# A change to a kernel

A Trainium2 kernel in Tile. Each change is traced through the code before it is run; then its result is given, and at the end why.

## The inputs

From the reference program:

~~~python
D_MODEL = 1024
BATCH = 1
SEQ = 512
DEPTH = 2
N_MIXERS = 2
NORM_EPS = 1e-6
D_RNN = 128 * round(4 * D_MODEL / (3 * 128))
LRU_BLOCKS = 16
LRU_BLOCK = D_RNN // LRU_BLOCKS
LRU_C = 8.0
CONV_WIDTH = 4
FOX_HEADS = 16
FOX_HEAD_DIM = D_MODEL // FOX_HEADS
QUERY_BLOCK = 128
PEER_HEADS = 8
PEER_KEYS = 128
PEER_EXPERTS = PEER_KEYS * PEER_KEYS
PEER_TOPK = 16
PEER_QDIM = 256
PEER_HALF = PEER_QDIM // 2
TOKEN_CHUNK = 128
kernel_name = 'hybrid_rglru_fox_peer_adaln'
~~~

The reference program's inputs, by name, type and shape:

~~~text
x: float32 [1, 512, 1024]
c: float32 [1, 1024]
l0_mix_norm_g: float32 [1024]
l0_mix_mod_w: float32 [1024, 3072]
l0_mix_mod_b: float32 [3072]
l0_lru_in_w: float32 [1024, 2816]
l0_lru_conv_w: float32 [4, 1408]
l0_lru_conv_b: float32 [1408]
l0_lru_ra_w: float32 [16, 88, 88]
l0_lru_ra_b: float32 [1408]
l0_lru_ri_w: float32 [16, 88, 88]
l0_lru_ri_b: float32 [1408]
l0_lru_lambda: float32 [1408]
l0_lru_out_w: float32 [1408, 1024]
l0_ffn_norm_g: float32 [1024]
l0_ffn_mod_w: float32 [1024, 3072]
l0_ffn_mod_b: float32 [3072]
l0_peer_q_w: float32 [1024, 2048]
l0_peer_subkey1: float32 [8, 128, 128]
l0_peer_subkey2: float32 [8, 128, 128]
l0_peer_u: float32 [16384, 1024]
l0_peer_v: float32 [16384, 1024]
l1_mix_norm_g: float32 [1024]
l1_mix_mod_w: float32 [1024, 3072]
l1_mix_mod_b: float32 [3072]
l1_fox_in_w: float32 [1024, 4112]
l1_fox_f_b: float32 [16]
l1_fox_q_norm_g: float32 [64]
l1_fox_k_norm_g: float32 [64]
l1_fox_out_w: float32 [1024, 1024]
l1_ffn_norm_g: float32 [1024]
l1_ffn_mod_w: float32 [1024, 3072]
l1_ffn_mod_b: float32 [3072]
l1_peer_q_w: float32 [1024, 2048]
l1_peer_subkey1: float32 [8, 128, 128]
l1_peer_subkey2: float32 [8, 128, 128]
l1_peer_u: float32 [16384, 1024]
l1_peer_v: float32 [16384, 1024]
~~~

## The kernel

This version passes the check below. Parts that the changes do not touch are left out, as marked.

~~~python
import itertools
import concourse.bass as bass
import concourse.tile as tile
from concourse import mybir
F32 = mybir.dt.float32
F32R = mybir.dt.float32r
BF = mybir.dt.bfloat16
F16 = mybir.dt.float16
I32 = mybir.dt.int32
U32 = mybir.dt.uint32
AF = mybir.ActivationFunctionType
OP = mybir.AluOpType
AX = mybir.AxisListType
PSUM = bass.MemoryType.PSUM
S = 512
D = 1024
TC = S // 128
KD = D // 128
DR = 1408
NR = DR // 128
EPS = 1e-6
FH = 16
FE = 64
NU = 2
LATE = 2
PH = 8
PK = 128
TOPK = 16
ROWN = [TOPK // (i + 1) for i in range(TOPK)]
ROWO = [sum(ROWN[:i]) for i in range(TOPK)]
NCAND = sum(ROWN)
NEG = -3.0e38
NFIRST = 68
XT = 32
EARLY = (4, 0, 0, 2, 0, 2, 2, 2)
NEARLY = sum(EARLY)
PUMP = (4.15, 1.35)
QROWS = 6
LAG = 2
AHEAD = 6
RX = 20
RS = 1.6
GP = ((54.4 + 1.3 * RX) * RS + 119.7 + 1.35 * (XT - RX)) / (NFIRST - 13)
GSCALE = 32768.0
M1 = 6
RING = 8
MB = 2
LP = 1.55
AT = 4
LAGR = 5
LAGP = 2
LAGS = 1
SQL = 4
PACE = 2.15
class Ctx:
    pass
def pool(tc, **kw):
    return tc.tile_pool(reuse_waits="tile", **kw)
def padded(pool, n, shape, dtype, **kw):
    size = 1
    for x in shape[1:]:
        size *= x
    t = pool.tile([shape[0], n + size], dtype, **kw)[:, n:]
    return t if len(shape) == 2 else t.rearrange("p (a b c) -> p a b c", b=shape[2], c=shape[3])
def bcast_rows(ap, n, length):
    return bass.AP(tensor=ap.tensor, offset=ap.offset, ap=[[0, n], [1, length]])
def setup(tc, ctx, g, x, c, out):
    nc = tc.nc
    g.tc, g.nc = tc, nc
    g.const = ctx.enter_context(pool(tc, name="const", bufs=1))
    g.hp = ctx.enter_context(pool(tc, name="hp", bufs=1))
    g.wraw = ctx.enter_context(pool(tc, name="wraw", bufs=2))
    g.wsp = ctx.enter_context(pool(tc, name="wsp", bufs=4))
    g.rows = ctx.enter_context(pool(tc, name="rows", bufs=1))
    g.small = ctx.enter_context(pool(tc, name="small", bufs=2))
    g.work = ctx.enter_context(pool(tc, name="work", bufs=2))
    g.dram = ctx.enter_context(pool(tc, name="dram", bufs=1, space=bass.MemoryType.DRAM))
    g.sc = g.const.tile([128, D], F32, name="sc")
    nc.sync.dma_start(g.sc, bcast_rows(c, 128, D))
    nc.scalar.activation(g.sc, g.sc, AF.Silu)
    xs = [g.dram.tile([S, D], F32, name=f"xs{i}") for i in range(3)]
    g.outs = [x[0], *xs, out[0]]
    g.xdram = x[0]
    ji = offsets(g, g.work)
    g.ident = g.const.tile([128, 128], F32, name="ident")
    nc.vector.tensor_scalar(g.ident, ji, 0.0, None, op0=OP.is_equal)
    g.identr = g.const.tile([128, 128], F32R, name="identr")
    nc.vector.tensor_copy(g.identr, g.ident)
    g.mhalf = g.const.tile([128, 1], F32, name="mhalf")
    nc.vector.memset(g.mhalf, -0.5)
    g.spare = g.const.tile([128, 48], F32, name="spare")
    g.order = range(TC)
    g.nw = None
def offsets(g, pool):
    ji = pool.tile([128, 128], I32, name="ji", tag="ji", bufs=1)
    g.nc.gpsimd.iota(ji, pattern=[[1, 128]], base=0, channel_multiplier=-1)
    return ji
def load_x(g, queue):
    for _ in x_loads(g, queue):
        pass
    g.nguard = pool(g.tc, name="nw", bufs=TC, side="right")
    g.nw = g.nguard.__enter__()
    g.rown = {}
def x_loads(g, queue):
    g.xguard = pool(g.tc, name="xp", bufs=1, side="right")
    xp = g.xguard.__enter__()
    g.X = []
    g.xnext = g.outs.pop(0)
    for t in range(TC):
        xt = xp.tile([128, D], F32, name=f"x{t}")
        queue.dma_start(xt, g.xdram[t * 128:(t + 1) * 128, :])
        g.X.append(xt)
        yield
def store_x(g, t, half=None):
    ds = slice(0, D) if half is None else slice(half * 512, half * 512 + 512)
    g.tc.keep_in_program_order(g.nc.scalar.dma_start(g.xnext[t * 128:(t + 1) * 128, ds], g.X[t][:, ds]))
def drop_x(g):
    if g.nw:
        g.nguard.__exit__(None, None, None)
        g.nw = None
    g.xguard.__exit__(None, None, None)
    g.xdram = g.xnext
class Stream:
    def __init__(self, g, items, ahead=3):
        self.g, self.ahead = g, ahead
        self.blocks = [(i, b) for i in items for b in range(i[2])]
        self.raw, self.parts = None, []
        self.n = self.loads = 0
        self.third = None
        self.on_pool = False
        self.next = None
        self.spare = None
        self.hold = None
        self.pin = lambda x: x
        self.folded = None
    def fetch(self):
        (src, shape, n), b = next(x for x in self.blocks[len(self.parts):] if x[1] == 0)
        self.loads += 1
        raw, bufs = self.g.wraw, 2
        if self.third and self.loads % 3 == 0:
            raw, bufs = self.third[self.loads // 3 % len(self.third)], 1
        self.next = raw.tile([128, n, *shape], F32, name="wraw", tag="wraw", bufs=bufs)
        self.g.nc.sync.dma_start(self.next, src)
    def fill(self, last):
        g, nc = self.g, self.g.nc
        last = min(last, len(self.blocks) - 1)
        while len(self.parts) <= last:
            (src, shape, n), b = self.blocks[len(self.parts)]
            if b == 0:
                if self.next is None:
                    self.fetch()
                self.raw, self.next = self.next, None
            raw = self.raw[:, b]
            sp = self.spare or g.wsp
            hi = sp.tile([128, *shape], F32R, name="whi", tag="whi")
            if src is self.folded:
                self.pin(nc.scalar.activation(hi, raw, AF.Copy))
                c = slice(32, 32 + FH)
                self.pin(nc.vector.tensor_sub(hi[:, :, c], raw[:, :, c], hi[:, :, :FH]))
                self.parts.append((hi,))
                continue
            lo = sp.tile([128, *shape], F32R, name="wlo", tag="wlo")
            self.pin(nc.scalar.activation(hi, raw, AF.Copy))
            if self.hold is None:
                self.pin((nc.gpsimd if self.on_pool else nc.vector).tensor_sub(lo, raw, hi))
            else:
                self.hold.append((lo, raw, hi))
            self.parts.append((hi, lo))
# ... lines 169 to 177 left out
def mod_gen(g, pool, mwT, sub, rows, bufs=2, pin=True, queue=None, ring=None, unit=1.2):
# ... lines 179 to 186 left out
    for k, r in enumerate(rows):
# ... lines 188 to 192 left out
        if KD <= r < 2 * KD:
            nc.vector.tensor_scalar(dot, dot, sub.b[:, r:r + 1], 1.0, op0=OP.add, op1=OP.add)
# ... lines 195 to 197 left out
        if k + bufs < len(rows):
            got.append(load(rows[k + bufs]))
        yield unit
def mod_pool(g, pool, mwT, sub, rows, bufs):
    nc = g.nc
    V, A, P = nc.vector, nc.scalar, nc.gpsimd
    pin = g.tc.keep_in_program_order
    if any(KD <= r < 2 * KD for r in rows):
        bg = pool.tile([128, KD], F32, name="mbg", tag="mbg", bufs=1)
        V.scalar_tensor_tensor(bg, sub.b[:, KD:2 * KD], 1.0, sub.g, op0=OP.add, op1=OP.mult)
    def summed(r, wf):
        dot = pool.tile([128, 1], F32, name="qdot", tag="qdot", bufs=4)
        pin(A.activation(wf, wf, AF.Copy, accum_out=dot))
# ... lines 211 to 221 left out
    for k, r in enumerate(rows):
        wf = got.pop(0)
        pin(P.tensor_tensor(wf, wf, g.sc, op=OP.mult))
        late.append((r, wf))
        if len(late) > LAG:
            summed(*late.pop(0))
        if k + bufs - LAG < len(rows):
            got.append(load(rows[k + bufs - LAG]))
# ... lines 230 to 237 left out
    line = g.dram.tile([KD, 128], F32, name="line", tag="line", bufs=2)
    ps = psum.tile([128, S], F32, name="pacc", tag="acc")
# ... lines 240 to 244 left out
def natural(g, psum, h, tokens, out, half, tag="tp", bufs=1):
    ps = psum.tile([128, 4, 128], F32, name="nat", tag=tag, bufs=bufs)
    for k in range(4):
        for i, part in enumerate(h):
# ... lines 249 to 251 left out
def split(g, hi, lo, raw, eng=None):
    g.nc.scalar.activation(hi, raw, AF.Copy)
    (eng or g.nc.vector).tensor_sub(lo, raw, hi)
def norm_first(g, mwT, sub):
    tc, nc = g.tc, g.nc
    V, A, T = nc.vector, nc.scalar, nc.tensor
# ... lines 258 to 262 left out
    with pool(tc, name="mw0", bufs=10) as mw, pool(tc, name="nw", bufs=2) as nw, \
# ... lines 264 to 287 left out
        V.scalar_tensor_tensor(bg, sub.b[:, KD:2 * KD], 1.0, sub.g, op0=OP.add, op1=OP.mult)
# ... lines 289 to 308 left out
        for t in g.order:
# ... lines 310 to 312 left out
            if t < 2:
                columns.append(dot((0, KD + 1)[t]))
        columns.pop(0)()
        w, ps, hold = [], [], []
        def high(b):
            g.stream.spare, g.stream.hold, g.stream.pin = nw if b < 2 else None, hold, pin
            w.append(g.stream.take(0))
            g.stream.spare, g.stream.hold, g.stream.pin = None, None, lambda x: x
        def products(s):
            for b in range(min(s + 1, m)):
                if s == b:
                    ps.append(g.lps.tile([128, S], F32, name="pacc", tag="acc"))
# ... lines 325 to 333 left out
        for k in range(KD):
# ... lines 335 to 339 left out
            if k + 1 < KD:
                if k:
                    columns.append(dot(KD + k + 1))
                columns.append(dot(k + 1))
# ... lines 344 to 355 left out
def normed_rows(g, nw, t, bufs=3):
    nc = g.nc
    V, A = nc.vector, nc.scalar
    X = g.X[t]
    xn = nw.tile([128, D], F32, name="xn", tag="xn", bufs=bufs)
    ss = nw.tile([128, 2], F32, name="ss", tag="ss")
    half = [slice(i * D // 2, (i + 1) * D // 2) for i in range(2)]
    for i in range(2):
        A.activation(xn[:, half[i]], X[:, half[i]], AF.Square, scale=D ** -0.5, accum_out=ss[:, i:i + 1])
    ms = nw.tile([128, 1], F32, name="ms", tag="ms")
    V.tensor_scalar(ms, ss[:, 0:1], ss[:, 1:2], EPS, op0=OP.add, op1=OP.add)
# ... lines 367 to 371 left out
def squares(g, t, i):
    if t not in g.rown:
        g.rown[t] = [g.nw.tile([128, n], F32, name=name, tag=name)
                     for n, name in ((D, "xn"), (2, "ss"), (1, "ms"), (1, "rs"))]
    xn, ss = g.rown[t][:2]
    half = slice(i * D // 2, (i + 1) * D // 2)
    g.tc.keep_in_program_order(g.nc.scalar.activation(xn[:, half], g.X[t][:, half], AF.Square, scale=D ** -0.5,
                                                      accum_out=ss[:, i:i + 1]))
def root(g, t):
    _, ss, ms, rs = g.rown[t]
    pin = g.tc.keep_in_program_order
    pin(g.nc.vector.tensor_scalar(ms, ss[:, 0:1], ss[:, 1:2], EPS, op0=OP.add, op1=OP.add))
# ... lines 384 to 389 left out
def norm(g, cols, ffn):
    tc, nc = g.tc, g.nc
    V, A, T = nc.vector, nc.scalar, nc.tensor
# ... lines 393 to 395 left out
    with pool(tc, name="hw", bufs=2) as nw, pool(tc, name="nps1", bufs=1, space=PSUM) as psum:
# ... lines 397 to 412 left out
        with pool(tc, name="nps0", bufs=1, space=PSUM) as psum0:
# ... lines 414 to 420 left out
            for i in range(int(ffn), 2):
                squares(g, last, i)
            root(g, last)
# ... lines 424 to 443 left out
def proj_early(g, psum, h, m, n=S, between=None):
# ... lines 445 to 447 left out
    ps = [psum.tile([128, S], F32, name="pacc", tag="acc")[:, :n] for _ in range(m)]
# ... lines 449 to 457 left out
def proj_t(g, psum, h, n=S, bank=None, pin=lambda x: x):
    nc = g.nc
    whi, wlo = g.stream.take()
    hhi, hlo = h
    ps = (psum.tile([128, S], F32, name="pacc", tag="acc") if bank is None else bank)[:, :n]
# ... lines 463 to 475 left out
def out_plan(src, nk):
    plan = []
    for half in range(2):
        k = 0
        while k < nk:
            n = 2 if k + 4 <= nk else 1
            m = min(2, nk - k)
            plan.append((src[half][:, k:k + n * m, :], (m, 512), n))
            k += n * m
    return plan
def out_proj(g, psum, y, nk, grow, bg, third):
    T = g.nc.tensor
    yhi, ylo = y
    load_x(g, g.nc.gpsimd)
    for half in range(2):
# ... lines 491 to 493 left out
        held = 2 + half
# ... lines 495 to 509 left out
        for t in range(TC):
# ... lines 511 to 515 left out
            if not half:
                squares(g, t, 0)
                bg.pump(1.2)
            elif t < TC - 1:
                if t:
                    scaled(g, t - 1)
                squares(g, t, 1)
                root(g, t)
# ... lines 524 to 531 left out
    def tile(self, *a, **k):
        self.n += 1
        return self.pools[(self.n - 1) % len(self.pools)].tile(*a, **k)
# ... lines 535 to 559 left out
def lru(g, h, head, conv, bias, lam, during, grow_fn, after):
    tc, nc = g.tc, g.nc
    V, A = nc.vector, nc.scalar
    with pool(tc, name="lruy", bufs=1) as ly:
# ... lines 564 to 566 left out
        with pool(tc, name="lru", bufs=1) as lp, pool(tc, name="lruw", bufs=2) as lw:
# ... lines 568 to 581 left out
            V.tensor_scalar(den, th, 3.0, None, op0=OP.add)
            V.reciprocal(den, den)
            V.tensor_scalar(u, th, -1.0, 1.0, op0=OP.mult, op1=OP.add)
# ... lines 585 to 594 left out
            with pool(tc, name="lps2", bufs=2, space=PSUM) as psum2:
# ... lines 596 to 599 left out
                def gates(chunks):
                    sg, T, m = {}, {}, {}
                    for o in chunks:
                        gh, gl = g.stream.take()
                        ins = [i for i in (o - 1, o, o + 1) if 0 <= i < NR]
                        for w in range(2):
# ... lines 606 to 611 left out
                            sg[o, w] = lw.tile([128, S], F32, name=f"sg{w}", tag=f"sg{w}")
                            A.activation(sg[o, w], ps, AF.Tanh, scale=0.5, bias=gb[:, w, o:o + 1])
                    for o in chunks:
                        r = sg[o, 0]
# ... lines 616 to 618 left out
                    for o in chunks:
                        m[o] = lw.tile([128, S], F32, name="m", tag="m")
                        tc.keep_in_program_order(A.activation(m[o], T[o], AF.Sqrt, scale=0.25))
                    for o in chunks:
                        a, i_ = sg[o, 0], sg[o, 1]
                        V.scalar_tensor_tensor(m[o], a, 1.0, m[o], op0=OP.add, op1=OP.mult)
                        V.scalar_tensor_tensor(i_, i_, 1.0, xc[o], op0=OP.add, op1=OP.mult)
                        V.tensor_mul(m[o], m[o], i_)
                        hs = T[o]
                        V.tensor_tensor_scan(hs, a, m[o], 0.0, op0=OP.mult, op1=OP.add)
                        V.tensor_mul(hs, hs, ge[o])
                        split(g, yhi[:, o, :], ylo[:, o, :], hs)
                for j in range(NR):
# ... lines 632 to 637 left out
                    for k in (2, 1, 0):
                        V.scalar_tensor_tensor(xc[j], xp[:, k:k + S], cv[:, j, k:k + 1], xc[j],
                                               op0=OP.mult, op1=OP.add)
                    xh[j] = lw.tile([128, S], F32R, name="xh", tag="xh", bufs=4)
                    xl[j] = lw.tile([128, S], F32R, name="xl", tag="xl", bufs=4)
                    split(g, xh[j], xl[j], xc[j])
# ... lines 644 to 657 left out
def finish_mixer(g, y, nk, grow, after):
    with pool(g.tc, name="ysp", bufs=1) as yp, pool(g.tc, name="mw", bufs=2) as mw, \
# ... lines 660 to 663 left out
        for k in range(nk):
            split(g, yhi[:, k, :], ylo[:, k, :], y[:, k, :])
        out_proj(g, psum, (yhi, ylo), nk, grow, Background(*after(mw)), mw)
def atanh2(g, out, u, u2):
    V = g.nc.vector
    V.tensor_mul(u2, u, u)
    n = 8
    V.tensor_scalar(out, u2, 2.0 / (2 * n + 1), 2.0 / (2 * n - 1), op0=OP.mult, op1=OP.add)
    for k in range(n - 2, -1, -1):
        V.tensor_mul(out, out, u2)
        V.tensor_scalar(out, out, 2.0 / (2 * k + 1), None, op0=OP.add)
# ... lines 675 to 687 left out
def peer_plan(q_w, sk, uT, v):
# ... lines 689 to 696 left out
    for k in range(-AHEAD // 2, PK // 2):
        if k >= 0:
            plan.append(down[k])
        if k + AHEAD // 2 < PK // 2 and not stored(k + AHEAD // 2):
            plan.append(up[k + AHEAD // 2])
    return plan
def peer(g, norm_fn, u, v, grow_fn, query_rows, nq, last_rows, nd, cost):
    tc, nc = g.tc, g.nc
    V, A, T = nc.vector, nc.scalar, nc.tensor
# ... lines 706 to 711 left out
    with pool(tc, name="pk", bufs=1) as pk:
# ... lines 713 to 724 left out
        def first_up(psum, c, ps=None):
            ps = proj_t(g, psum, h, NX) if ps is None else ps
            at = pa.tile([128, NX], F32, name="at", tag="at", bufs=4)
# ... lines 728 to 731 left out
        for i, c in enumerate(ups_after(0)):
            if i == 2:
                done.append(proj_t(g, None, h, NX, bank))
# ... lines 735 to 762 left out
        def search(hd):
# ... lines 764 to 767 left out
            for i in range(8):
                n = ROWN[i]
                V.tensor_tensor(cand[:, :, ROWO[i]:ROWO[i] + n], v2[:, :, 0:n],
                                v1[:, :, i:i + 1].to_broadcast([128, TC, n]), op=OP.add)
            V.tensor_tensor(cand[:, :, ROWO[8]:NCAND], v1[:, :, 8:16],
                            v2[:, :, 0:1].to_broadcast([128, TC, 8]), op=OP.add)
            for t in range(TC):
                top16(top[:, t, hd, :], pos[:, t, hd, :], cand[:, t, :], NCAND)
        def queries(pw, psum, banks):
# ... lines 777 to 780 left out
            def scores(hd, w, qh, ql, skh, skl):
# ... lines 782 to 787 left out
                turned.append((hd, w, sc))
# ... lines 789 to 800 left out
            for hd in range(PH):
                for w in range(2):
# ... lines 803 to 812 left out
                    todo.append([hd, w, qh, ql])
# ... lines 814 to 833 left out
        def fold(x, n, last):
            while n > 2:
                V.tensor_tensor(x[:, 0:n // 2, :], x[:, 0:n:2, :], x[:, 1:n:2, :], op=OP.add)
                n //= 2
            a, b = (x[:, i, :].rearrange("p (h k) -> p h k", h=PH) for i in range(2))
            V.tensor_tensor(last, a, b, op=OP.add)
        def route_half(t, q):
            if q == 0:
# ... lines 842 to 848 left out
                for w, src in enumerate((d1, idxs[1][:, t])):
# ... lines 850 to 852 left out
                    env["tab"].append(x)
# ... lines 854 to 880 left out
        def weights():
# ... lines 882 to 885 left out
            V.tensor_reduce(gs, ex, axis=AX.X, op=OP.add)
            V.reciprocal(gs, gs)
        def route(t):
# ... lines 889 to 895 left out
            e.append(gt.rearrange("p a b -> p (a b)"))
            if t >= nd - 1:
                ei = (pk if t >= nd else rt).tile([128, 128], I32, name="ei", tag="ei" if t >= nd else "back")
                V.scalar_tensor_tensor(ei, e[0], float(PK), e[1], op0=OP.mult, op1=OP.add)
                e.append(ei)
            yield RS * 1.1
        def looked_up(t, pu, pw, psum):
# ... lines 903 to 912 left out
            def fetch(j):
# ... lines 914 to 926 left out
                rows.append(r)
# ... lines 928 to 958 left out
            V.reciprocal(inv[own], most[own])
# ... lines 960 to 981 left out
        def dense_gates(t, pu, pw, psum, todo):
# ... lines 983 to 989 left out
            for i, s in enumerate((e1, e2, gt)):
# ... lines 991 to 1021 left out
            for b in range(8):
# ... lines 1023 to 1039 left out
                todo.append((t * 8 + b, p2, pg))
            if t == nd - 1:
                products(*todo.pop())
        def gathered(t, out):
# ... lines 1044 to 1047 left out
                rows = env["gat"].tile([128, D], F32, name="rows", tag="gat")
# ... lines 1049 to 1058 left out
            for j in range(128):
# ... lines 1060 to 1062 left out
                if j + RING < 128:
                    ahead.append(fetch(u, j + RING))
# ... lines 1065 to 1067 left out
            for j in range(128):
# ... lines 1069 to 1074 left out
                else:
                    i = V.scalar_tensor_tensor(acc, r, w, acc, op0=OP.mult, op1=OP.add)
                tc.keep_in_program_order(i)
                yield 1.2
            out.append(acc)
# ... lines 1080 to 1092 left out
        for t in range(nd, TC):
            rest.append([])
            late.append(gathered(t, rest[-1]))
# ... lines 1096 to 1119 left out
        with pool(tc, name="vw", bufs=2) as vw, pool(tc, name="vps", bufs=2, space=PSUM) as psum:
# ... lines 1121 to 1197 left out
            for t in range(TC - 1, -1, -1):
# ... lines 1199 to 1204 left out
                for d in range(2):
# ... lines 1206 to 1209 left out
                    add = add_gated(g, t, ds, acc[t][d] if t < nd else rest[t - nd][0][:, ds], env["grow"])
                    if t:
                        add()
                        if g.outs:
                            squares(g, t, d)
                    else:
                        late.append(add)
                for d, add in enumerate(late):
                    add()
# ... lines 1219 to 1223 left out
                elif t:
                    if t < TC - 1:
                        scaled(g, t + 1)
                    root(g, t)
# ... lines 1228 to 1230 left out
def log_sigmoid(g, lp, z, n):
    V, A = g.nc.vector, g.nc.scalar
    a, b, c, d = (lp.tile([n, S], F32, name=f"ls{i}", tag=f"ls{i}") for i in range(4))
    A.activation(a, z, AF.Abs)
    A.activation(a, a, AF.Tanh, scale=0.5)
    V.tensor_scalar(b, a, 3.0, None, op0=OP.add)
    V.reciprocal(b, b)
    V.tensor_scalar(a, a, -1.0, 1.0, op0=OP.mult, op1=OP.add)
    V.tensor_mul(a, a, b)
    atanh2(g, c, a, b)
    V.tensor_scalar(d, z, 0.0, None, op0=OP.min)
# ... lines 1242 to 1249 left out
def fox(g, norm_fn, fb, qg, kg, during, grow_fn, after):
    tc, nc = g.tc, g.nc
    V, A, T = nc.vector, nc.scalar, nc.tensor
    cx = g.dram.tile([FH, 2, 4, S], F32R, name="cx")
    with pool(tc, name="foxy", bufs=1) as fy:
# ... lines 1255 to 1258 left out
        with pool(tc, name="fox", bufs=1) as fp:
# ... lines 1260 to 1262 left out
            def values(half, own, psum, ws, between=None):
                acc = {t: psum.tile([128, 512], F32, name="vacc", tag="vacc", bufs=2) for t in own}
                for i in range(KD // 2):
                    if len(ws) == i:
                        ws.append(g.stream.take(0))
# ... lines 1268 to 1280 left out
            for _ in steps:
                pass
            qgc = fp.tile([128, 1], F32, name="qgc")
            nc.sync.dma_start(qgc, qg)
            kgc = fp.tile([128, 1], F32, name="kgc")
            nc.sync.dma_start(kgc, kg)
            V.tensor_scalar(qgc, qgc, FE ** -0.5, None, op0=OP.mult)
            fbc = fp.tile([FH, 1], F32, name="fbc")
            nc.sync.dma_start(fbc, fb)
            sel = fp.tile([128, 128 + NU * 4 - 2], F32, name="sel")
            V.memset(sel, 0.0)
            for hd in range(2):
                r = NU * 4 - 2 + hd
                V.memset(sel[hd * 64:hd * 64 + 64, r:r + 1], 1.0)
            def chosen(i, u):
                r = NU * 4 - 2 - u * 4 - i * 2
                return sel[:, r:r + 128]
            selT = fp.tile([128, 2, NU, 128], F32R, name="selT")
            mask = fp.tile([128, 128], F32, name="mask")
            V.tensor_scalar(mask, offsets(g, g.work), 0.5, -1.0e30, op0=OP.is_gt, op1=OP.mult)
            with pool(tc, name="foxf", bufs=1) as ff, \
                    pool(tc, name="fps0", bufs=1, space=PSUM) as psum:
                values(0, order[2:], psum, ws)
                ps = psum.tile([128, S], F32, name="pacc", tag="acc")
                wf, = g.stream.take()
                for k in range(KD):
                    for x in h:
                        T.matmul(ps, wf[:, k, :], x[:, k, :], start=(k == 0 and x is hhi), stop=(k == KD - 1 and x is hlo))
                z = ff.tile([FH, S], F32, name="z")
                A.activation(z, ps[32:32 + FH], AF.Copy)
                V.scalar_tensor_tensor(z, ps[:FH], fbc, z, op0=OP.add, op1=OP.add)
                lf = log_sigmoid(g, ff, z, FH)
                one = ff.tile([FH, S], F32, name="one")
                V.tensor_tensor(one, z, z, op=OP.is_equal)
                cum = ff.tile([FH, S], F32, name="cum")
                V.tensor_tensor_scan(cum, one, lf, 0.0, op0=OP.mult, op1=OP.add)
                oner = ff.tile([FH, S], F32R, name="oner")
                V.tensor_copy(oner, one)
                ch = ff.tile([FH, S], F32R, name="ch")
                cl = ff.tile([FH, S], F32R, name="cl")
                split(g, ch, cl, cum)
                nch = ff.tile([FH, S], F32R, name="nch")
                ncl = ff.tile([FH, S], F32R, name="ncl")
                V.tensor_scalar(nch, ch, -1.0, None, op0=OP.mult)
                V.tensor_scalar(ncl, cl, -1.0, None, op0=OP.mult)
                for side, rows in enumerate(((oner, oner, ch, cl), (nch, ncl, oner, oner))):
                    for i, r in enumerate(rows):
                        tc.keep_in_program_order(nc.gpsimd.dma_start(cx[:, side, i, :], r))
                for i in range(2):
                    for u in range(NU):
                        ps = psum.tile([128, 128], F32, name="selps", tag="selps", bufs=2)
                        T.transpose(ps, chosen(i, u), g.ident)
                        A.activation(selT[:, i, u, :], ps, AF.Copy)
                ws = []
                values(1, order[:2], eps, ws)
                values(1, order[2:], psum, ws)
            eguard.__exit__(None, None, None)
            with pool(tc, name="foxw", bufs=2) as fw, \
                    pool(tc, name="fps", bufs=2, space=PSUM) as psum:
                pin = tc.keep_in_program_order
                n = S // NU
                stacks, pending = {}, []
                count = {"chunk": 0, "slot": 0}
                def product(*a, **k):
                    pin(T.matmul(*a, **k))
                def soon(chunks, act, slot=0):
                    pending.append((count["chunk"] + chunks, slot, act))
                def proj(done):
                    whi, wlo = g.stream.take()
                    ps = psum.tile([128, S], F32, name="pacc", tag="acc")
                    for k in range(KD):
                        product(ps, whi[:, k, :], hhi[:, k, :], start=(k == 0), stop=False)
                        product(ps, whi[:, k, :], hlo[:, k, :], start=False, stop=False)
                        product(ps, wlo[:, k, :], hhi[:, k, :], start=False, stop=(k == KD - 1))
                        if k == KD - 1:
                            done(ps)
                        yield
                def early_gate(j):
                    def done(ps):
                        A.activation(y[:, j, :], ps, AF.Tanh, scale=0.5)
                    return proj(done)
                def late_gate(j):
                    def done(ps):
                        sg = fw.tile([128, S], F32, name="sg", tag="sq", bufs=1)
                        A.activation(sg, ps, AF.Tanh, scale=0.5)
                        soon(0, lambda: V.scalar_tensor_tensor(y[:, j, :], sg, 1.0, y[:, j, :], op0=OP.add, op1=OP.mult),
                             (j + 1) * 8 + LAGP + LAGS)
                    return proj(done)
                def pair(j, lag):
                    ss = psum.tile([128, n], F32, name="ssq", tag="n", bufs=1)
                    raw, root = [], []
                    def evicted(i, gc):
                        def done(ps):
                            sq = fw.tile([128, S], F32, name="sq", tag="sq", bufs=1)
                            A.activation(sq, ps, AF.Square)
                            raw.append(fw.tile([128, S], F32, name="raw", tag=f"raw{i}"))
                            A.activation(raw[i], ps, AF.Copy, scale=gc)
                            soon(SQL, lambda: squares(i, sq))
                        return done
                    def squares(i, sq):
                        for u in range(NU):
                            product(ss, chosen(i, u), sq[:, u * n:(u + 1) * n], start=(i == 0 and u == 0),
                                    stop=(i == 1 and u == NU - 1))
                        if i == 1:
                            V.tensor_scalar(ss, ss, 1.0 / FE, EPS, op0=OP.mult, op1=OP.add)
                            V.reciprocal(ss, ss)
                            A.activation(ss, ss, AF.Sqrt)
                            root.extend(fw.tile([128, n], F32R, name=x, tag=x, bufs=1) for x in ("rh", "rl"))
                            split(g, *root, ss)
                            soon(lag, lambda: scaled_by(0))
                            soon(lag + 2, lambda: scaled_by(1))
                            soon(lag + 2, lambda: stacked(j, raw), (j - 1) * 8)
                    def scaled_by(i):
                        b = psum.tile([128, S], F32, name="rsb", tag="n", bufs=1)
                        for u in range(NU):
                            us = slice(u * n, (u + 1) * n)
                            product(b[:, us], selT[:, i, u, :], root[0], start=True, stop=False)
                            product(b[:, us], selT[:, i, u, :], root[1], start=False, stop=True)
                        V.tensor_mul(raw[i], raw[i], b)
                    for i, gc in enumerate((qgc, kgc)):
                        yield from proj(evicted(i, gc))
                def stacked(j, raw):
                    qn, kn = raw
                    stacks[j] = []
                    for par in range(2):
                        own = slice(par * 64, par * 64 + 64)
                        oth = slice(64 - par * 64, 128 - par * 64)
                        hd = j * 2 + par
                        qs = fw.tile([128, S], F32R, name="qs", tag="qs", bufs=4)
                        qx = fw.tile([68, S], F32R, name="qx", tag="qx", bufs=4)
                        A.activation(qs[own], qn[own], AF.Copy)
                        V.tensor_sub(qs[oth], qn[own], qs[own])
                        A.activation(qx[0:64], qn[own], AF.Copy)
                        nc.gpsimd.dma_start(qx[64:68], cx[hd, 0])
                        stacks[j].append([qs, qx])
                    for par in range(2):
                        own = slice(par * 64, par * 64 + 64)
                        oth = slice(64 - par * 64, 128 - par * 64)
                        hd = j * 2 + par
                        ks = fw.tile([128, S], F32R, name="ks", tag="ks", bufs=4)
                        kx = fw.tile([68, S], F32R, name="kx", tag="kx", bufs=4)
                        A.activation(ks[own], kn[own], AF.Copy)
                        A.activation(ks[oth], kn[own], AF.Copy)
                        V.tensor_sub(kx[0:64], kn[own], ks[own])
                        nc.gpsimd.dma_start(kx[64:68], cx[hd, 1])
                        stacks[j][par] += [ks, kx]
                def fillers():
                    yield from pair(0, 12)
                    for j in range(LATE):
                        yield from early_gate(j)
                    yield from pair(1, LAGR)
                    for j in range(2, KD):
                        yield from pair(j, LAGR)
                    for j in range(LATE, KD):
                        yield from late_gate(j)
                bg = Background(*during(fw))
                fill = fillers()
                live = [True]
                def due(every=False):
                    k = 0
                    while k < len(pending):
                        c, slot, act = pending[k]
                        if count["slot"] >= slot and (every or count["chunk"] >= c):
                            pending.pop(k)
                            act()
                        else:
                            k += 1
                def step(m=1):
                    for _ in range(m):
                        if live[0]:
                            live[0] = next(fill, 0) is None
                        count["chunk"] += 1
                        due()
                class Head:
                    pass
                def scores(x, qb):
                    if qb == 0:
                        if x.par == 0:
                            x.vs = fw.tile([128, TC, 4, 64], F32R, name="vs", tag="vs")
                            x.vj = vt[:, :, x.j * 128:(x.j + 1) * 128]
                            split(g, x.vs[:, :, 0:4:3, :], x.vs[:, :, 1:3, :], x.vj.rearrange("p t (a b) -> p t a b", b=64))
                        x.pt = []
                    m = (qb + 1) * 128
                    qsl = slice(qb * 128, m)
                    qs, qx, ks, kx = stacks[x.j][x.par]
                    sc = psum.tile([128, S], F32, name="s", tag="s")
                    product(sc[:, :m], qs[:, qsl], ks[:, :m], start=True, stop=False)
                    product(sc[:, :m], qx[:, qsl], kx[:, :m], start=False, stop=True)
                    V.tensor_add(sc[:, qsl], sc[:, qsl], mask)
                    nm = fw.tile([128, 1], F32, name="nm", tag="nm", bufs=4)
                    V.tensor_reduce(nm, sc[:, :m], axis=AX.X, op=OP.max, negate=True)
                    p = fw.tile([128, S], F32, name="p", tag="p", bufs=LAGP + 2)
                    l = fw.tile([128, 1], F32, name="l", tag="l", bufs=4)
                    A.activation(p[:, :m], sc[:, :m], AF.Exp, bias=nm, accum_out=l)
                    V.reciprocal(l, l)
                    V.tensor_scalar(p[:, :m], p[:, :m], l, None, op0=OP.mult)
                    return p
                def turned(x, qb, p):
                    tp = psum.tile([128, TC, 128], F32, name="tp", tag="tp")
                    for kb in range(qb + 1):
                        pin(T.transpose(tp[:, kb, :], p[:, kb * 128:kb * 128 + 128], g.ident))
                    half = qb // 2
                    if qb == 2 * half:
                        x.pt.append([fw.tile([128, qb + 2, 256], F32R, name=f"{t}{half}", tag=f"{t}{half}", bufs=1)
                                     for t in ("pth", "ptl")])
                    pth, ptl = x.pt[half]
                    hsl = slice(qb % 2 * 128, qb % 2 * 128 + 128)
                    split(g, pth[:, :qb + 1, hsl], ptl[:, :qb + 1, hsl], tp[:, :qb + 1, :])
                def summed(x, half):
                    if half == 0:
                        x.o = psum.tile([128, S], F32, name="o", tag="o", bufs=1)
                    nk = 2 * half + 2
                    for kb in range(nk):
                        first = max(0, kb - 2 * half) * 128
                        v = x.vs[:, kb, 2 * x.par:2 * x.par + 2, :].rearrange("p a b -> p (a b)")
                        for w in x.pt[half]:
                            product(x.o[:, half * 256 + first:half * 256 + 256], v, w[:, kb, first:],
                                    start=(kb == 0 and w is x.pt[half][0]), stop=(kb == nk - 1 and w is x.pt[half][1]))
                    if half == 0:
                        return
                    own = slice(x.par * 64, x.par * 64 + 64)
                    oth = slice(64 - x.par * 64, 128 - x.par * 64)
                    yj = y[own, x.j, :].rearrange("p (a b) -> p a b", b=128)
                    to = x.vj[own] if x.j < LATE else yj
                    parts = [x.o[w].rearrange("p (a b) -> p a b", b=128) for w in (own, oth)]
                    A.activation(to, parts[1], AF.Copy)
                    V.tensor_tensor(to, parts[0], to, op=OP.add)
                    if x.j < LATE:
                        V.scalar_tensor_tensor(yj, yj, 1.0, to, op0=OP.add, op1=OP.mult)
                step(4 * KD + LATE * KD)
                heads, before = [], []
                pace = 0.0
                slots = 8 * KD
                while True:
                    i = count["slot"]
                    hd, qb = divmod(i, TC)
                    now = None
                    if i < slots:
                        x = Head()
                        x.j, x.par = divmod(hd, 2)
                        if qb == 0:
                            if x.par:
                                x.vs, x.vj = heads[-1].vs, heads[-1].vj
                            heads.append(x)
                        x = heads[-1]
                        now = (x, qb, scores(x, qb))
                    elif not pending and not live[0]:
                        break
                    pace += PACE
                    m = int(pace)
                    pace -= m
                    step(m - m // 2)
                    before.append(now)
                    was = before.pop(0) if len(before) > LAGP else None
                    if was:
                        turned(*was)
                    step(m // 2)
                    at = (i - LAGP - LAGS) % TC, (i - LAGP - LAGS) // TC
                    if at[0] in (1, 3) and 0 <= at[1] < 2 * KD:
                        summed(heads[at[1]], at[0] // 2)
                    count["slot"] += 1
                    due()
                    if i % 6 == 2:
                        bg.pump(1.2)
                    if i == slots - 8:
                        grow = grow_fn(psum)
                bg.finish()
        finish_mixer(g, y, KD, grow, after)
def model(tc, *aps):
    from contextlib import ExitStack
    a = dict(zip(NAMES, aps))
    g = Ctx()
    subs = ("l0_mix", "l0_ffn", "l1_mix", "l1_ffn")
    with ExitStack() as ctx:
        setup(tc, ctx, g, a["x"], a["c"], a["out"])
# ... lines 1556 to 1599 left out
def layouts(inp):
# ... lines 1601 to 1624 left out
    for w, name in enumerate(("l0_lru_ra_w", "l0_lru_ri_w")):
# ... lines 1626 to 1665 left out
def kernel(**inputs):
# ... lines 1667 to 1671 left out
    aps = [nc.dram_tensor(k, v.shape, mybir.dt.from_np(v.dtype), kind="ExternalInput").ap() for k, v in arrays.items()]
    aps.append(nc.dram_tensor("out_0_dram", (1, S, D), F32, kind="ExternalOutput").ap())
# ... lines 1674 to 1677 left out
~~~

## The check

Each version is built for the chip and then run in the instruction-level simulator with its race detector on. The run must end, and the outputs must be finite and agree with the reference within bounds. A version can fail by a data race, a semaphore race, a deadlock, NaN or inf, wrong values, a read of memory that it has not written, or a refusal by the build. The simulator fills memory that was never written with NaN and refuses most reads of bytes that still belong to an earlier tile. Tile gives a tile its slot at its first write; tiles of one tag take their slots in the order in which the code first writes them, while other ready work may be reordered; a deadlock over slots is found when the kernel is built. The race detector takes semaphore waits and drains, with what follows from them, as order. Queue order serves between TensorE's matmuls and transposes, except in the row-tile case below; on another engine it does not order a compute instruction's write after an earlier compute instruction's read, whatever the distance. It also counts as data races, when nothing orders them, two engines on one PSUM bank and 32-partition quadrant, reads included; two matmuls from different row tiles of one tiling mode into one bank and quadrant; and two Pool instructions in which different Q7 cores both read or both write the same 16 partitions, the cores being counted from each operand's start partition. A wait on an engine's compute instruction covers its earlier compute instructions. Most reads of SBUF or PSUM bytes last written under another tensor's name are refused, padding included.

## Change 1, to the kernel above

~~~diff
--- before.py
+++ after.py
@@ -47,7 +47,7 @@
 MB = 2
 LP = 1.55
 AT = 4
-LAGR = 5
+LAGR = 8
 LAGP = 2
 LAGS = 1
 SQL = 4
~~~

### Trace

1. The diff has one hunk: `LAGR = 5` becomes `LAGR = 8`. The printed user of the constant is `fox`, in `fillers`: `yield from pair(1, LAGR)` and `yield from pair(j, LAGR)` for j from 2 to 7. In `pair` it delays `scaled_by(0)`, `scaled_by(1)` and `stacked`. The buffers reached are the PSUM tag "n" (`ss` and `rsb`, `bufs=1`), the tags rh/rl (`bufs=1`) and raw0/raw1, and qs/qx/ks/kx. No shape or index changes.

2. The clock. `step` calls `next(fill, 0)`, then `count["chunk"] += 1`, then `due()`. `proj` yields KD = 8 times and calls `done(ps)` in its eighth `next`. For a pair whose first chunk is c0, the q product finishes while the count is c0+7, and the k product while it is c0+15. `soon(SQL, ...)` adds 4, so `squares(0)` runs at c0+11 and `squares(1)` at c0+19. The latter registers `scaled_by(0)` for c0+19+lag, and `scaled_by(1)` and `stacked` for c0+21+lag.

3. First pair, with lag 12, which is unchanged: c0 = 0, `squares(1)` at 19, `scaled_by(0)` at 31, `scaled_by(1)` at 33. Two early gates take chunks 16 to 31, so pair 1 starts at c0 = 32 and its `squares(0)` runs at 43. Tag "n" is therefore used by ss(0), both rsb tiles of pair 0, then ss(1). Nothing interleaves.

4. Pair 1 at the old value: c0 = 32, `squares(1)` at 51, `scaled_by(0)` at 56, `scaled_by(1)` at 58. Pair 2 starts at 48, its q product finishes at 55, and its `squares(0)` runs at 59. The order in tag "n" is ss(1), rsb, rsb, ss(2). The margin is a single chunk.

5. Pair 1 at the new value: `scaled_by(0)` at 51+8 = 59, `scaled_by(1)` at 61, `stacked` due at 61 subject to its slot condition (j-1)*8 = 0. Pair 2's `squares(0)` is still at 59. Which of the two acts at 59 comes first? `pending` is scanned in append order; `scaled_by(0)` was appended at 51 and pair 2's `squares` at 55. So at 59 the order is rsb0(1), then ss(2) receives its first writes. At 61 comes rsb1(1). Both `scaled_by` entries have slot 0, so `count["slot"] >= slot` does not shift them.

6. Does ss(2) give its place back before rsb1(1) needs it? Creating `ss` early at the start of `pair` takes no place; its first write does, at 59:
`product(ss, chosen(i, u), sq[:, u * n:(u + 1) * n], start=(i == 0 and u == 0), stop=(i == 1 and u == NU - 1))`.
Its remaining accesses are the i == 1 matmuls, the scale, reciprocal, Sqrt and `split(g, *root, ss)`, all issued from pair 2's `squares(1)` at 48+19 = 67. The tile stays live from 59 to 67.

7. Tag "n" is declared `bufs=1` for both `ss` and `rsb`, so rsb1(1) at 61 has to wait for the release of ss(2).

8. Could the scheduler escape by running the i == 1 matmuls of ss(2) ahead of rsb1(1)? `product` is `pin(T.matmul(*a, **k))`, and pin is `tc.keep_in_program_order`. The rsb1(1) matmuls of chunk 61 precede the ss(2) matmuls of chunk 67 on TensorE. So rsb1(1) waits for ss(2)'s release, the release waits for the matmuls at 67, and those are held behind rsb1(1). That is a closed cycle on every schedule.

9. The middle and last pairs repeat the pattern: pairs are 16 chunks apart for j = 1 to 7, so for pair 4 (c0 = 80) `scaled_by(0)` and pair 5's `squares(0)` meet at 107 and `scaled_by(1)` comes at 109. Pair 7 has no successor and would be clean, but the first cycle is already at pair 1.

10. Other places: raw0 and raw1 take fw's two buffers. Pair 3's q eviction is at 64+7 = 71, after pair 1's raw0 was to be last read in `stacked` at 61, so raw alone would not block. The consumer at the first slots, `stacks[x.j][x.par]`, uses pair 0, stacked at 33 within the first 48 steps. Pair 1's stacks are first wanted at slot 8; at PACE 2.15 the count there is about 48+17 = 65, past 61, so no Python lookup fails before the build meets the cycle.

11. Weighing: the slot cycle over PSUM tag "n" between rsb1(1) and ss(2) is certain, since it rests on `bufs=1` and pinned matmuls. It is met when the kernel is scheduled, before any value could be wrong. Race or value faults would need a program that schedules. The forecast is a deadlock found by the build.

Verdict before the run: it deadlocks (chance of passing: 3 in 100).

### Result

The version deadlocked.

~~~text
DeadlockException: Deadlock detected!
Tile vs_16152 (needed by I-16153, InstActivation from kernel.py::253) is waiting for a slot of tag 'vs' (without tag= or offset=, a tile's tag is its name) of pool 'foxw' (bufs=2); all of that tag's slots are held by vs_15571, vs_15847.
Tile wraw_16267 (needed by I-16268, InstDMACopy from kernel.py::143) is waiting for a slot of tag 'wraw' (without tag= or offset=, a tile's tag is its name) of pool 'wraw' (bufs=2); all of that tag's slots are held by wraw_15690, wraw_15976.
Tile mw_15893 (needed by I-15894, InstDMACopy from kernel.py::183) is waiting for a slot of tag 'gat' of pool 'foxw' (bufs=1); all of that tag's slots are held by mw_15651.
Tile whi_15839 (needed by I-15841, InstActivation from kernel.py::163) is waiting for a slot of tag 'whi' (without tag= or offset=, a tile's tag is its name) of pool 'wsp' (bufs=4); all of that tag's slots are held by whi_15471, whi_15536, whi_15586, whi_15692.
Tile rsb_15762 (needed by I-15763, InstMatmult from kernel.py::1345) is waiting for a slot of tag 'n' of pool 'fps' (bufs=1); all of that tag's slots are held by ssq_15585.
If the tiles on a line above must be live at the same time, raise bufs= for their tag or give some of them another tag.
  line 1674, in kernel: with tile.TileContext(nc) as tc:
~~~

## Trying a fix

Steps 5 to 8 found it: `rsb_15762`, pair 1's second `rsb` (chunk 61), waits at `InstMatmult` for tag 'n' of 'fps' (`bufs=1`), held by `ssq_15585`, pair 2's `ss` (first written at 59). The other four lines of the message are followers. The repair tried here orders `ss` after both `rsb` tiles.

~~~diff
--- before.py
+++ after.py
@@ -1376,5 +1376,5 @@
                             raw.append(fw.tile([128, S], F32, name="raw", tag=f"raw{i}"))
                             A.activation(raw[i], ps, AF.Copy, scale=gc)
-                            soon(SQL, lambda: squares(i, sq))
+                            soon(SQL + 3 * (1 - i), lambda: squares(i, sq))
                         return done
                     def squares(i, sq):
~~~

With `LAGR = 8` kept, pair 1's `rsb` tiles come at 59 and 61, and pair 2's `ss` at 62 to 67; later pairs repeat this every 16 chunks. The new risk is tag "sq", `bufs=1`: its first tile is read at c0+14, one chunk before the next is written at c0+15. No PSUM is added, and `stacked` at 61 still precedes slot 8 near 65. Both margins are one chunk, but the schedule is fixed in Python. Chance of passing: 94 in 100.

The patched version passed the check.

The run confirms that `squares(0)` at c0+14 orders the slots for the build, and that one "sq" slot still suffices; the patched version was not run on a chip. The patch cures the fault and keeps `LAGR = 8`. It gives up three of the eight chunks between a pair's two `squares`, also for pair 0, which did not need it. The message prints no pair number, so the pair numbers in the try are inferred from the recount.

## Why change 1 failed

The deciding rule is that a single slot is taken at a tile's first write and freed after its last use, while pinned TensorE instructions keep program order. A tile filled over two deferred actions therefore bars any other tile of its tag between them. The rule comes from the check's text and from the `bufs=1` and `pin` of the code. Before the change `LAGR = 5` protected these lines, with the margin that step 4 gives.

On a chip. The build stops while the instructions are being ordered, so no program exists and nothing reaches a chip.

The trace in hindsight. Steps 5 to 8 decided it, and they hold: pair 1's `scaled_by(1)` falls between pair 2's two `squares`. The recount agrees, as do the 56, 58 and 59 of step 4 and the 107 and 109 of step 9. Step 10's other tags named no second fault, and the patched version showed none. The vs, wraw, gat and whi waits of the message were consequences, since they went away once the first `squares` alone was moved.

To carry over. When a lag constant is raised and a single-slot tag is shared by a tile filled over two deferred actions and by later tiles, compute the chunk of every first and last use for neighbouring pairs. A slot cycle closes if a pinned matmul first writes another tile of that tag between the two halves and the second half holds pinned matmuls too.
